# A change to a kernel

A Trainium2 kernel in Tile. Each change is traced through the code before it is run; then its result is given, and at the end why.

## The inputs

From the reference program:

~~~python
D_MODEL = 2048
BATCH = 1
SEQ = 256
DEPTH = 1
NSA_HEADS = 8
NSA_KV_GROUPS = 2
NSA_HEAD_DIM = 128
CMP_LEN = 32
CMP_STRIDE = 16
SLC_BLOCK = 64
SLC_TOPK = 8
WINDOW = 512
WIN_QBLOCK = 128
SLC_QBLOCK = 64
SSD_INNER = D_MODEL
SSD_HEAD_DIM = 64
SSD_HEADS = SSD_INNER // SSD_HEAD_DIM
SSD_GROUPS = 4
SSD_STATE = 128
SSD_CONV = 4
SSD_CHUNK = 128
RET_HEADS = 4
RET_QK_DIM = 128
RET_V_DIM = 256
RET_CHUNK = 128
D_FF = -(-8 * D_MODEL // (3 * 256)) * 256
NSA_Q = NSA_HEADS * NSA_HEAD_DIM
NSA_KV = NSA_KV_GROUPS * NSA_HEAD_DIM
SSD_BC = SSD_GROUPS * SSD_STATE
SSD_CONV_DIM = SSD_INNER + 2 * SSD_BC
RET_QK = RET_HEADS * RET_QK_DIM
RET_V = RET_HEADS * RET_V_DIM
IN_SPLITS = (NSA_Q, 6 * NSA_KV, 3 * NSA_HEADS, SSD_INNER, SSD_CONV_DIM, SSD_HEADS, 2 * RET_QK, RET_V, RET_V, 3 * D_MODEL)
D_IN = sum(IN_SPLITS)
NEG_INF = -1e30
FORCE_SCORE = 1e9
EPS = 1e-6
kernel_name = 'hybrid_nsa_ssd_retention_block'
_first_inputs = setup_inputs
_narrow_inputs = setup_inputs
~~~

The reference program's inputs, by name, type and shape:

~~~text
x: float32 [1, 256, 2048]
norm_mix: float32 [1, 2048]
w_in: float32 [1, 2048, 16952]
cmp_k_pe: float32 [1, 32, 128]
cmp_k_w1: float32 [1, 4096, 128]
cmp_k_w2: float32 [1, 128, 128]
cmp_v_pe: float32 [1, 32, 128]
cmp_v_w1: float32 [1, 4096, 128]
cmp_v_w2: float32 [1, 128, 128]
conv_w: float32 [1, 4, 3072]
conv_b: float32 [1, 3072]
dt_bias: float32 [1, 32]
a_log: float32 [1, 32]
d_skip: float32 [1, 32]
ssd_norm: float32 [1, 2048]
ret_norm: float32 [1, 4, 256]
p_nsa: float32 [1, 1024, 2048]
p_ssd: float32 [1, 2048, 2048]
p_ret: float32 [1, 1024, 2048]
w_out: float32 [1, 2048, 2048]
norm_ffn: float32 [1, 2048]
w_gate: float32 [1, 2048, 5632]
w_up: float32 [1, 2048, 5632]
w_down: float32 [1, 5632, 2048]
norm_final: float32 [2048]
~~~

## The kernel

This version passes the check below. Parts that the changes do not touch are left out, as marked.

~~~python
import math
from collections import deque
from contextlib import ExitStack
import numpy as np
import concourse.bass as bass
import concourse.tile as tile
from concourse import mybir
F32 = mybir.dt.float32
F32R = mybir.dt.float32r
AF = mybir.ActivationFunctionType
OP = mybir.AluOpType
AX = mybir.AxisListType
PSUM = bass.MemoryType.PSUM
DRAM = bass.MemoryType.DRAM
P = 128
D = 2048
S = 256
NT = 2
KD = D // P
D_FF = 5632
KF = D_FF // P
EPS = 1e-6
NEG = -1e32
O_Q, O_KV, O_Z, O_X, O_B, O_C = 0, 1024, 2584, 4632, 6680, 7192
O_RQ, O_RV, O_RG, O_MG = 7736, 8760, 9784, 10808
NSA_SLOPES = [2.0 ** -(i + 1) for i in range(8)]
NCMP = 15
NC2 = 32
CMP_LEN, CMP_STRIDE = 32, 16
def _constants():
    f = np.float32
    i = np.arange(P)
    parts = {}
    parts["ident"] = np.eye(P, dtype=f)
    tri = (i[:, None] <= i[None, :]).astype(f)
    parts["tri"] = tri
    H, Lc = 4, P
    log_g = np.log1p(-np.exp2(-5.0 - np.arange(H, dtype=np.float64)))
    diff = (i[:, None] - i[None, :]).astype(np.float64)
    dmat = np.where(diff >= 0, np.exp(np.maximum(diff, 0.0) * log_g[:, None, None]), 0.0)
    sc = P ** -0.5
    parts["dmat"] = (dmat.transpose(2, 0, 1) * sc).reshape(P, H * P).astype(f)
    q_dec = np.exp((i + 1.0)[None, :] * log_g[:, None]) * sc
    parts["qdec"] = np.broadcast_to(q_dec.reshape(1, H * P), (P, H * P)).astype(f)
    parts["kdec"] = np.exp((Lc - 1.0 - i)[:, None] * log_g[None, :]).astype(f)
    d1 = (P + i[:, None] - np.arange(2 * P)[None, :]).astype(np.float64)
    parts["dist"] = np.where(d1 >= 0, -d1, NEG).astype(f)
    pos = np.arange(S).reshape(NT, P)
    end = np.arange(NCMP) * CMP_STRIDE + CMP_LEN - 1
    dc = (pos[:, :, None] - end[None, None, :]).astype(np.float64)
    parts["dcmp"] = np.where(dc >= 0, -dc, NEG).transpose(1, 0, 2).reshape(P, NT * NCMP).astype(f)
    parts["anyc"] = (dc >= 0).any(-1).T.astype(f)
    late = ("dmat", "qdec", "kdec")
    off, packed = {}, []
    for names in ([n for n in parts if n not in late], late):
        o = 0
        for n in names:
            off[n] = (o, o + parts[n].shape[1])
            o += parts[n].shape[1]
        packed.append(np.ascontiguousarray(np.concatenate([parts[n] for n in names], axis=1)))
    return packed[0], packed[1], off
_CST, _CSTR, _COFF = _constants()
_POFF = {}
def _params(i):
    def cols(a, n):
        return np.asarray(a).reshape(n, P).T
    parts = {
        "nmix": cols(i["norm_mix"], 16),
        "nffn": cols(i["norm_ffn"], 16),
        "ssdn": cols(i["ssd_norm"], 16),
        "retn": cols(i["ret_norm"], 8),
        "convw": np.asarray(i["conv_w"])[0].reshape(4, 24, P).transpose(2, 0, 1).reshape(P, 96),
        "convb": cols(i["conv_b"], 24),
        "kpe": np.asarray(i["cmp_k_pe"])[0].T,
        "vpe": np.asarray(i["cmp_v_pe"])[0].T,
        "dtb": np.broadcast_to(np.asarray(i["dt_bias"]), (P, 32)),
        "alog": np.broadcast_to(np.asarray(i["a_log"]), (P, 32)),
        "dskip": np.broadcast_to(np.asarray(i["d_skip"]), (P, 32)),
    }
    o = 0
    for n, a in parts.items():
        _POFF[n] = (o, o + a.shape[1])
        o += a.shape[1]
    return np.ascontiguousarray(np.concatenate(list(parts.values()), axis=1))
def _build(tc, a):
    nc = tc.nc
    ctx = ExitStack()
    w_in = a["w_in"]
    def pool(name, bufs=1, side=None, space=None, waits="tile"):
        kw = {}
        if space is not None:
            kw["space"] = space
        if side is not None:
            kw["side"] = side
        if space is not DRAM:
            kw["reuse_waits"] = waits
        es = ExitStack()
        p = es.enter_context(tc.tile_pool(name=name, bufs=bufs, **kw))
        return p, es
    cp, _c = pool("const", side="right")
    ctx.enter_context(_c)
    rawp, _c = pool("raw", 4, side="right")
    ctx.enter_context(_c)
    hlp, _c = pool("hl", 4)
# ... lines 105 to 113 left out
    def act(out, in_, func, **kw):
        nc.scalar.activation(out, in_, func, **kw)
    V = nc.vector
    def aux(name="ax"):
        return xp.tile([P, 512], F32, tag="ax", name=name)
    cst = cp.tile([P, _CST.shape[1]], F32, name="cst")
    prm = cp.tile([P, a["prm"].shape[1]], F32, name="prm")
    with tc.high_priority(offset=100000):
        nc.scalar.dma_start(prm, a["prm"])
    def C(n, of=None):
        lo, hi = _COFF[n]
        return (cst if of is None else of)[:, lo:hi]
    def R(n):
        lo, hi = _POFF[n]
        return prm[:, lo:hi]
    ident = C("ident")
    tri = C("tri")
    mhalf = cp.tile([P, 8], F32, name="mhalf")
    nc.gpsimd.memset(mhalf, -0.5)
    hconv = cp.tile([P, 120], F32, name="hconv")
    def transpose(out, in_):
        n = in_.shape[0]
        nc.tensor.transpose(out, in_, ident[:n, :n])
    def rsqrt(out, in_, scale, eps):
        n = out.shape[1]
        nc.gpsimd.tensor_scalar(out, in_, scale, eps, OP.mult, OP.add)
        nc.gpsimd.tensor_tensor(out, out, mhalf[:, :n], OP.pow)
    urgent, steady, slow = deque(), deque(), deque()
    def pump():
        for q in (urgent, steady, slow):
            if q:
                try:
                    next(q[0])
                except StopIteration:
                    q.popleft()
                return
    def drain(*queues):
        for q in queues:
            while q:
                for _ in q.popleft():
                    pass
    def pause(n):
        for _ in range(n):
            yield
    def stream(xh, xl, K, w, c0, n, evac, tail=0, before=None, fine=False):
        ps = [mp.tile([P, 512], F32, tag="mp", name=f"mp{t}") for t in range(NT)]
        cnt = 0
        held = []
        for kq in range(0, K, 2):
            if before is not None:
                before(kq)
            parts = lambda kq: [slice(0, 1), slice(1, 2)] if fine and kq == 0 else [slice(0, 2)]
            raw = rawp.tile([P, 2, 512], F32, tag="raw", name="raw")
            src = w[kq * P:(kq + 2) * P, c0:c0 + n].rearrange("(k p) c -> p k c", p=P)
            wh = hlp.tile([P, 2, 512], F32R, tag="wh", name="wh")
            wl = hlp.tile([P, 2, 512], F32R, tag="wl", name="wl")
            with tc.high_priority(offset=3000):
                for ks in parts(kq):
                    nc.sync.dma_start(raw[:, ks, :n], src[:, ks, :])
                    act(wh[:, ks, :n], raw[:, ks, :n], AF.Copy)
                    V.tensor_tensor(wl[:, ks, :n], raw[:, ks, :n], wh[:, ks, :n], OP.subtract)
            if kq == K - 4:
                drain(urgent)
            held += [(kq + kk, kk, t, wh, wl) for kk in range(2) for t in range(NT)]
            if kq >= K - 2 * tail and kq < K - 2:
                continue
            if tail and kq == K - 2:
                held.sort(key=lambda e: (e[2], e[0]))
            for k, kk, t, h, l in held:
                ts = slice(t * P, (t + 1) * P)
                o = ps[t][:, :n]
                for i, (xx, ww) in enumerate(((xh, h), (xh, l), (xl, h))):
                    mm = nc.tensor.matmul(o, xx[:, k, ts], ww[:, kk, :n], start=(k == 0 and i == 0),
                                          stop=(k == K - 1 and i == 2))
                    if tail and k >= K - 2 * tail:
                        tc.keep_in_program_order(mm)
                    cnt += 1
                    if cnt % 3 == 0:
                        pump()
                if tail and k == K - 1 and t < NT - 1:
                    evac(t, ps[t][:, :n])
            held = []
        drain(urgent, steady)
        for t in range(NT - 1 if tail else 0, NT):
            evac(t, ps[t][:, :n])
    def to_features(src, c0, scale, s0, dh, dl, k0):
        for b in range(0, 4, 2):
            ps = aux("tf")
# ... lines 202 to 212 left out
    def exchange(pl, src, queue, tag="tq", bufs=1):
        tq = pl.tile([P, 4, 8, 32], F32, tag=tag, name="tq", bufs=bufs)
        st = pl.tile([P, 4, 8, 32], F32, tag="xs", name="st_x", bufs=1)
        for t in range(NT):
            V.transpose(tq.rearrange("p b (f t) q -> p t f b q", t=NT)[:, t], src[:, t, :].rearrange("p (f b q) -> p f b q", f=4, b=4))
        for x in range(4):
            for b in range(4):
                queue.dma_start(st[32 * b:32 * b + 32, x], tq[32 * x:32 * x + 32, b])
        return st
    def quarters(d, k, n):
        return d[:, k:k + n, :].rearrange("p f (t a q) -> p a (f t) q", t=NT, a=4)
    def task_exchange(pl, src, dh, dl, k0, scale=None, gap=24, **kw):
        st = exchange(pl, src, nc.gpsimd, **kw)
        yield from pause(gap)
        oh, ol = quarters(dh, k0, 4), quarters(dl, k0, 4)
        if scale is not None:
            for f in range(4):
                v = st.rearrange("p a (f t) q -> p f a (t q)", f=4)[:, f]
                V.tensor_scalar(v, v, scale[:, f:f + 1], None, OP.mult)
        act(oh, st, AF.Copy)
        V.tensor_tensor(ol, st, oh, OP.subtract)
    uh = ap_.tile([P, KD, S], F32R, tag="ah", name="uh")
    ul = ap_.tile([P, KD, S], F32R, tag="al", name="ul")
    xt_pool, xt_es = pool("xt", side="right")
    xT = xt_pool.tile([P, KD, S], F32, name="xT")
    xsq = xt_pool.tile([P, 2, S], F32, name="xsq")
    xTr = a["xT"].rearrange("(k p) t -> p k t", p=P)
    ones = cp.tile([P, 1], F32, name="ones")
    nc.gpsimd.memset(ones, 1.0)
    idle = xt_pool.tile([P, 384], F32, name="idle")
    V.memset(idle, 0.0)
    warm = cp.tile([P, 1], F32, name="warm")
    def load_x(k, queue):
        queue.dma_start(xT[:, k, :], xTr[:, k, :])
    def use_x(k):
        sv = R("nmix")[:, k:k + 1]
        act(uh[:, k, :], xT[:, k, :], AF.Copy, scale=sv)
        V.scalar_tensor_tensor(ul[:, k, :], xT[:, k, :], sv, uh[:, k, :], OP.mult, OP.subtract)
    def square_x(k):
        if k < 2:
            act(xsq[:, k, :], xT[:, k, :], AF.Square)
        else:
            act(xT[:, k, :], xT[:, k, :], AF.Square)
            V.tensor_tensor(xsq[:, k % 2, :], xsq[:, k % 2, :], xT[:, k, :], OP.add)
    rstd = cp.tile([P, 2], F32, name="rstd")
    hrstd = cp.tile([P, 2], F32, name="hrstd")
    def row_norm(ps):
        for t in range(NT):
            for i in range(2):
                nc.tensor.matmul(ps[:, t:t + 1], xsq[:, i, t * P:(t + 1) * P], ones, start=(i == 0), stop=(i == 1))
        ssq = cp.tile([P, 2], F32, name="ssq")
        V.tensor_copy(ssq, ps[:, 0:2])
        rsqrt(rstd, ssq, 1.0 / D, EPS)
        V.tensor_scalar(hrstd, rstd, 0.5, None, OP.mult)
        V.tensor_scalar(hconv[:, 0:96], R("convw"), 0.5, None, OP.mult)
        V.tensor_scalar(hconv[:, 96:120], R("convb"), 0.5, None, OP.mult)
    def proj(c0, n, evac, **kw):
        stream(uh, ul, KD, w_in, c0, n, evac, **kw)
    nyp, ny_es = pool("nsay")
    bp, b_es = pool("bigT")
    ysh = bp.tile([P, KD, S], F32R, tag="bh", name="ysh")
    ysl = bp.tile([P, KD, S], F32R, tag="bl", name="ysl")
    np1, np1_es = pool("nsa1")
    def evac_to(get, scale=None):
        box = []
        def f(t, ps):
            if not box:
                box.append(get())
            n = ps.shape[1]
            act(box[0][:, t, :n], ps, AF.Copy, scale=(rstd if scale is None else scale)[:, t:t + 1])
        f.box = box
        return f
    def conv_pair(src, c0, ch, dst):
        ps = aux("cv")
        for b in range(2):
            for t in range(NT):
                transpose(ps[:, b * S + t * P: b * S + (t + 1) * P],
                          src[:, t, c0 + b * P: c0 + (b + 1) * P])
                yield
        for b in range(2):
            c = ch + b
            pv = ps[:, b * S:(b + 1) * S]
            d = dst[:, b, :]
            act(d, pv, AF.Identity, scale=hconv[:, 72 + c:73 + c], bias=hconv[:, 96 + c:97 + c])
            for j in range(1, 4):
                wj = hconv[:, (3 - j) * 24 + c:(3 - j) * 24 + c + 1]
                V.scalar_tensor_tensor(d[:, j:], pv[:, :S - j], wj, d[:, j:], OP.mult, OP.add)
        th = sp_.tile([P, 2, S], F32, tag="th", name="th", bufs=2)
        act(th, dst, AF.Tanh)
        V.scalar_tensor_tensor(dst, th, 1.0, dst, OP.add, OP.mult)
    HN = 1056
    hpieces = ((0, 512), (512, 256), (768, 288))
    hps = [[(mp if c == 0 else xp).tile([P, 512], F32, tag="mp" if c == 0 else "ax", name="hp") for _ in range(NT)]
           for c in range(3)]
    with tc.high_priority(offset=90000):
# ... lines 308 to 313 left out
    for k in range(KD):
        raw = xt_pool.tile([P, HN], F32, tag="hraw", name="hraw", bufs=5)
        wh = xt_pool.tile([P, HN], F32R, tag="hwh", name="hwh", bufs=3)
        wl = xt_pool.tile([P, HN], F32R, tag="hwl", name="hwl", bufs=3)
        with tc.high_priority(offset=3000):
# ... lines 319 to 333 left out
        for c, (c0, n) in enumerate(hpieces):
# ... lines 335 to 345 left out
    bt = sp_.tile([P, NT, 512], F32, tag="t4a", name="bt")
    ct = sp_.tile([P, NT, 544], F32, tag="t4b", name="ct")
# ... lines 348 to 350 left out
        c0, n = hpieces[c]
        for t in range(NT):
            act(ct[:, t, c0 - 512:c0 - 512 + n], hps[c][t][:, 0:n], AF.Copy, scale=rstd[:, t:t + 1])
    bc = sp_.tile([P, 8, S], F32, name="bc")
    btok = sp_.tile([P, 4, P], F32, name="btok")
    sm = sp_.tile([P, 10, 64], F32, name="sm")
    def task_b():
        yield from pause(4)
        for c in range(0, 4, 2):
            yield from conv_pair(bt, c * P, 16 + c, bc[:, c:c + 2, :])
        yield from pause(10)
        ps = aux("bk")
        for g in range(4):
            transpose(ps[:, g * P:(g + 1) * P], bc[:, g, 0:P])
            yield
        act(btok, ps.rearrange("p (g n) -> p g n", g=4), AF.Copy)
    steady.append(task_b())
    steady.append(conv_pair(ct, 0, 20, bc[:, 4:6, :]))
    def s64(i):
        return sm[:, i, :]
    def s3(i):
        return sm[:, i, :].rearrange("p (t h) -> p t h", t=NT)
# ... lines 373 to 375 left out
    adram = dp.tile([32, NT, P], F32, name="adram")
    def task_dt():
# ... lines 378 to 393 left out
        ps = aux("acum")
# ... lines 395 to 400 left out
        act_t = sp_.tile([32, NT, P], F32, name="act_t")
# ... lines 402 to 406 left out
    def h8(v):
        return v.rearrange("p (h q) -> p h q", h=8)
    def b64(v):
        return v.unsqueeze(2).broadcast_to([P, 8, 64])
    erows, ys, zs = {}, {}, {}
    def task_decay(g):
        hs = slice(8 * g, 8 * g + 8)
        erow = erows[g] = sp_.tile([P, 8, NT, P], F32, tag="e8", name="erow", bufs=2)
# ... lines 415 to 417 left out
        ps = aux("cb")
# ... lines 419 to 422 left out
        cbm = sp_.tile([P, NT, P], F32, tag="cbm", name="cbm")
# ... lines 424 to 442 left out
    def task_x(g, xg):
        hs = slice(8 * g, 8 * g + 8)
        erow = erows[g]
        xc = sp_.tile([P, 4, S], F32, tag="xc", name="xc")
# ... lines 447 to 449 left out
        xdt = sp_.tile([P, NT, 512], F32, tag="xdt", name="xdt")
        y = ys[g] = sp_.tile([P, NT, 512], F32, tag="y", name="y")
        xw = sp_.tile([P, 512], F32, tag="xw", name="xw")
# ... lines 453 to 462 left out
        ps = aux("st")
        nc.tensor.matmul(ps, btok[:, g, :], xw, start=True, stop=True)
        yield
        prev = sp_.tile([P, 512], F32, tag="prev", name="prev")
# ... lines 467 to 474 left out
        ps = aux("yo")
        nc.tensor.matmul(ps, bc[:, 4 + g, P:S], prev, start=True, stop=True)
        yield
        yo = sp_.tile([P, 512], F32, tag="prev", name="yo")
        V.tensor_tensor(h8(yo), h8(ps), b64(eac[:, hs]), OP.mult)
        V.tensor_tensor(y[:, 1, :], y[:, 1, :], yo, OP.add)
    def task_z(g, zg):
        y = ys[g]
        sq = sp_.tile([P, 4], F32, tag="sq", name="sq")
        for t in range(NT):
            th = sp_.tile([P, 512], F32, tag="th", name="thz", bufs=2)
            act(th, zg[:, t, :], AF.Tanh)
            V.scalar_tensor_tensor(zg[:, t, :], th, 1.0, zg[:, t, :], OP.add, OP.mult)
            V.tensor_tensor(y[:, t, :], y[:, t, :], zg[:, t, :], OP.mult)
            act(zg[:, t, :], y[:, t, :], AF.Square, accum_out=sq[:, t:t + 1])
        rsqrt(sq[:, 2:4], sq[:, 0:2], 1.0 / 512, EPS)
        for t in range(NT):
            V.tensor_scalar(y[:, t, :], y[:, t, :], sq[:, 2 + t:3 + t], None, OP.mult)
        yield from task_exchange(sp_, y, ysh, ysl, 4 * g, R("ssdn")[:, 4 * g:4 * g + 4])
    for g in range(4):
        steady.append(task_decay(g))
        ev = evac_to(lambda: sp_.tile([P, NT, 512], F32, tag="t4a", name="xg"))
        proj(O_X + 512 * g, 512, ev)
        steady.append(task_x(g, ev.box[0]))
        ev = evac_to(lambda: sp_.tile([P, NT, 512], F32, tag="t4b", name="zg"), hrstd)
        proj(O_Z + 512 * g, 512, ev)
        steady.append(task_z(g, ev.box[0]))
    n4 = lambda nm: (lambda: np1.tile([P, NT, 512], F32, tag="n4", name=nm, bufs=2))
# ... lines 503 to 505 left out
    s_es.close()
    mpool, m_es = pool("merge", side="right")
    merged = mpool.tile([P, NT, D], F32, name="merged")
    ynh = nyp.tile([P, 8, S], F32R, name="ynh")
    ynl = nyp.tile([P, 8, S], F32R, name="ynl")
    gp, g_es = pool("mgate", side="right")
    np2, np2_es = pool("nsa2", side="right")
    kTh = np2.tile([P, 2, 2, S], F32R, name="kTh")
    kTl = np2.tile([P, 2, 2, S], F32R, name="kTl")
    vth = np2.tile([P, NT, 2, S], F32R, name="vth")
    vtl = np2.tile([P, NT, 2, S], F32R, name="vtl")
    gates = np2.tile([P, NT, 24], F32, name="gates")
    blk = {}
    for b in range(2):
        blk[b] = np2.tile([P, CMP_LEN, NC2], F32, tag="bp", name=f"blk{b}", bufs=2)
    kch = np2.tile([P, NC2], F32R, name="kch")
    kcl = np2.tile([P, NC2], F32R, name="kcl")
    vch = np2.tile([NCMP, 2, P], F32R, name="vch")
    vcl = np2.tile([NCMP, 2, P], F32R, name="vcl")
    def split(dh, dl, src):
        act(dh, src, AF.Copy)
        V.tensor_tensor(dl, src, dh, OP.subtract)
    def mm3(out, lh, ll, rh, rl, start=True, stop=True):
        nc.tensor.matmul(out, lh, rh, start=start, stop=False)
        yield
        nc.tensor.matmul(out, lh, rl, start=False, stop=False)
        yield
        nc.tensor.matmul(out, ll, rh, start=False, stop=stop)
        yield
    def task_blocks():
        yield from pause(3)
        for b, nm in ((0, "kpe"), (1, "vpe")):
            nc.gpsimd.memset(blk[b].rearrange("p l (g n) -> p l g n", g=2)[:, :, :, NCMP:16], 0.0)
            ps = aux("kc")
            for g in range(2):
                for t in range(NT):
                    transpose(ps[:, g * S + t * P:g * S + (t + 1) * P],
                              kc[:, t, b * S + g * P:b * S + (g + 1) * P])
                    yield
            for g in range(2):
                pv = ps[:, g * S:(g + 1) * S]
                win = bass.AP(tensor=pv.tensor, offset=pv.offset,
                              ap=[list(pv.ap[0]), [1, CMP_LEN], [CMP_STRIDE, NCMP]])
                V.tensor_tensor(blk[b][:, :, g * 16:g * 16 + NCMP], win,
                                R(nm).unsqueeze(2).broadcast_to([P, CMP_LEN, NCMP]), OP.add)
    def task_compress():
        for b, nm in ((0, "k"), (1, "v")):
            w1 = a[f"cmp_{nm}_w1"].rearrange("(l d) e -> d l e", d=P)
            w2 = np2.tile([P, P], F32, tag="w2", name="w2", bufs=2)
            nc.gpsimd.dma_start(w2, a[f"cmp_{nm}_w2"])
            ps = aux("c1")
            for q in range(4):
                wq = np2.tile([P, 8, P], F32, tag="w1", name="wq", bufs=2)
                nc.gpsimd.dma_start(wq, w1[:, 8 * q:8 * q + 8, :])
                for l in range(8):
                    nc.tensor.matmul(ps[:, 0:NC2], wq[:, l, :], blk[b][:, 8 * q + l, :],
                                     start=(q == 0 and l == 0), stop=(q == 3 and l == 7))
                    yield
            u = np2.tile([P, 4, NC2], F32, tag="gelu", name="u")
            act(u[:, 0, :], ps[:, 0:NC2], AF.Copy)
            V.tensor_tensor(u[:, 1, :], u[:, 0, :], u[:, 0, :], OP.mult)
            V.tensor_scalar(u[:, 1, :], u[:, 1, :], 0.044715, 1.0, OP.mult, OP.add)
            V.tensor_tensor(u[:, 1, :], u[:, 1, :], u[:, 0, :], OP.mult)
            act(u[:, 2, :], u[:, 1, :], AF.Tanh, scale=math.sqrt(2.0 / math.pi))
            V.tensor_scalar(u[:, 2, :], u[:, 2, :], 1.0, 0.5, OP.add, OP.mult)
            V.tensor_tensor(u[:, 3, :], u[:, 2, :], u[:, 0, :], OP.mult)
            yield from pause(8)
            ps = aux("c2")
            if b == 0:
                nc.tensor.matmul(ps[:, 0:NC2], w2, u[:, 3, :], start=True, stop=True)
                yield
                split(kch, kcl, ps[:, 0:NC2])
            else:
                for g in range(2):
                    nc.tensor.matmul(ps[0:NCMP, g * P:(g + 1) * P], u[:, 3, g * 16:g * 16 + NCMP], w2,
                                     start=True, stop=True)
                    yield
                split(vch, vcl, ps[0:NCMP, 0:S].rearrange("p (g d) -> p g d", g=2))
    def task_keys(src, sl):
        yield from pause(3)
        ps = aux("kt")
        for g in range(2):
            for t in range(NT):
                transpose(ps[:, g * S + t * P:g * S + (t + 1) * P], src[:, t, g * P:(g + 1) * P])
                yield
        split(kTh[:, :, sl, :], kTl[:, :, sl, :], ps.rearrange("p (g k) -> p g k", g=2))
    steady.append(task_blocks())
    box = {}
    def evac_v(t, b, ps):
        act(vth[:, t, b, :], ps, AF.Copy, scale=rstd[:, t:t + 1])
        V.scalar_tensor_tensor(vtl[:, t, b, :], ps, rstd[:, t:t + 1], vth[:, t, b, :], OP.mult, OP.subtract)
    def evac_ks(t, ps):
        if t == 0:
            box["ks"] = n4("ks")()
        act(box["ks"][:, t, 0:S], ps[:, 0:S], AF.Copy, scale=rstd[:, t:t + 1])
        evac_v(t, 0, ps[:, S:2 * S])
    proj(O_KV + 512, 512, evac_ks)
# ... lines 603 to 607 left out
    def evac_vw(t, ps):
        evac_v(t, 1, ps[:, 0:S])
        act(gates[:, t, :], ps[:, S:S + 24], AF.Tanh, scale=hrstd[:, t:t + 1])
        V.tensor_scalar(gates[:, t, :], gates[:, t, :], 1.0, 0.5, OP.add, OP.mult)
    proj(O_KV + 1280, 280, evac_vw)
    qT = {}
    def task_q(g, q):
        qT[g] = [np2.tile([P, 4, S], F32R, tag=n, name=n) for n in ("qTh", "qTl")]
        yield from pause(3)
        for jp in range(2):
            ps = aux("qt")
            for j in range(2):
                for t in range(NT):
                    transpose(ps[:, j * S + t * P:j * S + (t + 1) * P],
                              q[:, t, (2 * jp + j) * P:(2 * jp + j + 1) * P])
                    yield
            pv = ps.rearrange("p (j q) -> p j q", j=2)
            js = slice(2 * jp, 2 * jp + 2)
            act(qT[g][0][:, js, :], pv, AF.Copy, scale=P ** -0.5)
            V.scalar_tensor_tensor(qT[g][1][:, js, :], pv, P ** -0.5, qT[g][0][:, js, :], OP.mult, OP.subtract)
    def task_attend(g, t):
        nk = (t + 1) * P
        qs = slice(t * P, (t + 1) * P)
        gt = gates[:, t, 12 * g:12 * g + 12].rearrange("p (j b) -> p j b", j=4)
        st = np2.tile([P, 4, 12], F32, tag="st", name="st", bufs=2)
        mx, sm_, fa = st[:, :, 0:3], st[:, :, 3:6], st[:, :, 6:9]
        pc = np2.tile([P, 4, 16], F32, tag="pc", name="pc", bufs=2)
        pcv = pc[:, :, 0:NCMP]
        psc = aux("sc")
        for j in range(4):
            yield from mm3(psc[:, j * 16:(j + 1) * 16], qT[g][0][:, j, qs], qT[g][1][:, j, qs],
                           kch[:, g * 16:(g + 1) * 16], kcl[:, g * 16:(g + 1) * 16])
        pts = []
        for j in range(4):
            h = 4 * g + j
            V.scalar_tensor_tensor(pc[:, j, 0:NCMP], C("dcmp")[:, t * NCMP:(t + 1) * NCMP], NSA_SLOPES[h],
                                   psc[:, j * 16:j * 16 + NCMP], OP.mult, OP.add)
            if j % 2 == 0:
                pt = np2.tile([P, 2, 2, S], F32, tag="w1", name="pt", bufs=2)
                pts.append(pt)
            ps = aux("ss")
            yield from mm3(ps[:, 0:2 * nk], qT[g][0][:, j, qs], qT[g][1][:, j, qs],
                           kTh[:, g, :, 0:nk], kTl[:, g, :, 0:nk])
            dist = C("dist")[:, S - nk:S]
            V.scalar_tensor_tensor(pt[:, j % 2, :, 0:nk], dist.unsqueeze(1).broadcast_to([P, 2, nk]), NSA_SLOPES[h],
                                   ps[:, 0:2 * nk].rearrange("p (b k) -> p b k", b=2), OP.mult, OP.add)
        V.tensor_reduce(mx[:, :, 0], pcv, AX.X, OP.max, negate=True)
        for i in range(2):
            V.tensor_reduce(mx[:, 2 * i:2 * i + 2, 1:3], pts[i][:, :, :, 0:nk], AX.X, OP.max, negate=True)
        for j in range(4):
            act(pc[:, j, 0:NCMP], pc[:, j, 0:NCMP], AF.Exp, bias=mx[:, j, 0:1], accum_out=sm_[:, j, 0:1])
            for b in range(2):
                v = pts[j // 2][:, j % 2, b, 0:nk]
                act(v, v, AF.Exp, bias=mx[:, j, b + 1:b + 2], accum_out=sm_[:, j, b + 1:b + 2])
        V.reciprocal(fa, sm_)
        V.tensor_tensor(fa, fa, gt, OP.mult)
        V.tensor_scalar(fa[:, :, 0], fa[:, :, 0], C("anyc")[:, t:t + 1], None, OP.mult)
        V.tensor_tensor(pcv, pcv, fa[:, :, 0].unsqueeze(2).broadcast_to([P, 4, NCMP]), OP.mult)
        for i in range(2):
            v = pts[i][:, :, :, 0:nk]
            V.tensor_tensor(v, v, fa[:, 2 * i:2 * i + 2, 1:3].unsqueeze(3).broadcast_to([P, 2, 2, nk]), OP.mult)
        yield from pause(24)
        yps = aux("ny")
        ps = aux("pcT")
        for j in range(4):
            transpose(ps[0:NCMP, j * P:(j + 1) * P], pc[:, j, 0:NCMP])
            yield
        pT = np2.tile([P, 2, 512], F32R, tag="bp", name="pcT", bufs=2)
        split(pT[0:NCMP, 0, :], pT[0:NCMP, 1, :], ps[0:NCMP, :])
        todo = [(vch[:, g, :], vcl[:, g, :], pT[0:NCMP, 0, :], pT[0:NCMP, 1, :])]
        for b in range(2):
            for kb in range(t + 1):
                ps = aux("pT")
                for j in range(4):
                    transpose(ps[:, j * P:(j + 1) * P], pts[j // 2][:, j % 2, b, kb * P:(kb + 1) * P])
                    yield
                pT = np2.tile([P, 2, 512], F32R, tag="bp", name="pT", bufs=2)
                split(pT[:, 0, :], pT[:, 1, :], ps)
                yield from mm3(yps, *todo.pop(), start=(b == 0 and kb == 0), stop=False)
                gs = slice(g * P, (g + 1) * P)
                todo.append((vth[:, kb, b, gs], vtl[:, kb, b, gs], pT[:, 0, :], pT[:, 1, :]))
        yield from pause(3)
        yield from mm3(yps, *todo.pop(), start=False, stop=True)
        yv = yps.rearrange("p (j q) -> p j q", j=4)
        split(ynh[:, 4 * g:4 * g + 4, qs], ynl[:, 4 * g:4 * g + 4, qs], yv)
    def nsa_queries(g):
        ev = evac_to(n4("q"))
        proj(O_Q + 512 * g, 512, ev)
        steady.append(task_q(g, ev.box[0]))
        for t in range(NT):
            slow.append(task_attend(g, t))
    nsa_queries(0)
    def merge(b, yh, yl, K, w, after=None, chunks=range(4)):
        for c in chunks:
            cs = slice(c * 512, (c + 1) * 512)
            box = []
            def ev_gate(t, ps):
                if not box:
                    box.append(gp.tile([P, NT, 512], F32, tag="gt", name="gt"))
                act(box[0][:, t, :], ps, AF.Tanh, scale=hrstd[:, t:t + 1])
            proj(O_MG + b * D + c * 512, 512, ev_gate)
            gt = box[0]
            def ev_p(t, ps):
                if b == 1:
                    V.scalar_tensor_tensor(merged[:, t, cs], gt[:, t, :], 1.0, ps, OP.add, OP.mult)
                else:
                    V.scalar_tensor_tensor(gt[:, t, :], gt[:, t, :], 1.0, ps, OP.add, OP.mult)
                    nc.gpsimd.tensor_tensor(merged[:, t, cs], merged[:, t, cs], gt[:, t, :], OP.add)
            stream(yh, yl, K, w, c * 512, 512, ev_p)
            if after is not None:
                after(c)
    merge(1, ysh, ysl, KD, a["p_ssd"], chunks=(0,))
# ... lines 720 to 727 left out
    yrh = ryp.tile([P, 8, S], F32R, name="yrh")
    yrl = ryp.tile([P, 8, S], F32R, name="yrl")
    rp, r_es = pool("ret")
    cstr = rp.tile([P, _CSTR.shape[1]], F32, name="cstr")
    nc.gpsimd.dma_start(cstr, a["cstr"])
    rqT = rp.tile([P, 4, S], F32, name="rqT")
    rkT = rp.tile([P, 4, S], F32, name="rkT")
    qdT = rp.tile([P, 4, P], F32, name="qdT")
    kd = rp.tile([P, 4, P], F32, name="kd")
    rv = rp.tile([P, NT, 1024], F32, name="rv")
    rg = rp.tile([P, NT, 1024], F32, name="rg")
    yy = rp.tile([P, NT, 1024], F32, name="yy")
    rq = rp.tile([P, NT, 512], F32, tag="r4", name="rq", bufs=2)
    rk = rp.tile([P, NT, 512], F32, tag="r4", name="rk", bufs=2)
# ... lines 742 to 758 left out
    def task_ret(heads):
        yield from pause(3)
        for h in heads:
# ... lines 762 to 767 left out
            sT = rp.tile([P, NT, P], F32, tag="sT", name="sT", bufs=2)
# ... lines 769 to 773 left out
            rprev = rp.tile([P, 256], F32, tag="rprev", name="rprev", bufs=2)
# ... lines 775 to 783 left out
            bn = rp.tile([P, NT, 10], F32, tag="bn", name="bn", bufs=2)
# ... lines 785 to 790 left out
    def task_rg(c):
        cs = slice(c * 512, (c + 1) * 512)
        for t in range(NT):
            th = rp.tile([P, 512], F32, tag="rth", name="rth", bufs=2)
            act(th, rg[:, t, cs], AF.Tanh)
            V.scalar_tensor_tensor(rg[:, t, cs], th, 1.0, rg[:, t, cs], OP.add, OP.mult)
            V.tensor_tensor(yy[:, t, cs], yy[:, t, cs], rg[:, t, cs], OP.mult)
        yield from task_exchange(rp, yy[:, :, cs], yrh, yrl, 4 * c, R("retn")[:, 4 * c:4 * c + 4])
# ... lines 799 to 811 left out
    mh = mtp.tile([P, KD, S], F32R, name="mh")
    ml = mtp.tile([P, KD, S], F32R, name="ml")
# ... lines 814 to 830 left out
    fh = ap_.tile([P, KD, S], F32R, tag="ah", name="fh")
    fl = ap_.tile([P, KD, S], F32R, tag="al", name="fl")
    sq2 = cp.tile([P, NT, 4], F32, name="sq2")
    r2 = cp.tile([P, 3, NT], F32, name="r2")
    xres = a["x"].rearrange("(t p) c -> p t c", p=P)
    box = {}
    def open_x2():
        g_es.close()
        m_es.close()
        x2p, box["x2es"] = pool("x2", side="right")
        box["x2"] = x2p.tile([P, NT, D], F32, name="x2")
        for c in range(4):
            nc.gpsimd.dma_start(box["x2"][:, :, c * 512:(c + 1) * 512], xres[:, :, c * 512:(c + 1) * 512])
        box["tmp"], box["tmpes"] = pool("ftmp", side="right")
    def task_f(c):
        if c < 3:
            yield from pause(2)
            yield from task_exchange(box["tmp"], box["x2"][:, :, c * 512:(c + 1) * 512], fh, fl, c * 4,
                                     R("nffn")[:, 4 * c:4 * c + 4], tag="hb", bufs=2)
        else:
            yield from pause(4)
            yield from to_features(box["x2"], c * 512, R("nffn"), c * 4, fh, fl, c * 4)
    for c in range(4):
        cs = slice(c * 512, (c + 1) * 512)
        def ev_o(t, ps):
            if c == 0 and t == 0:
                open_x2()
            x2 = box["x2"]
            V.scalar_tensor_tensor(x2[:, t, cs], ps, 0.5, x2[:, t, cs], OP.mult, OP.add)
            jk = box["tmp"].tile([P, 512], F32, tag="jk", name="jk", bufs=2)
            act(jk, x2[:, t, cs], AF.Square, accum_out=sq2[:, t, c:c + 1])
# ... lines 862 to 872 left out
    hh = hp_.tile([P, KF, S], F32R, name="hh")
    hl = hp_.tile([P, KF, S], F32R, name="hl")
    def task_hidden(hb, i):
        yield from pause(2)
        yield from task_exchange(tmp_p, hb, hh, hl, 4 * i, tag="hb", bufs=2)
    for i in range(11):
        hbox = []
        def ev_g(t, ps):
            if not hbox:
                hbox.append(tmp_p.tile([P, NT, 512], F32, tag="hb", name="hb", bufs=2))
            th = tmp_p.tile([P, 512], F32, tag="jk", name="fth", bufs=2)
            act(th, ps, AF.Tanh, scale=r2[:, 1, t:t + 1])
            V.scalar_tensor_tensor(hbox[0][:, t, :], th, 1.0, ps, OP.add, OP.mult)
        stream(fh, fl, KD, a["w_gate"], i * 512, 512, ev_g)
        hb = hbox[0]
        def ev_u(t, ps):
            V.scalar_tensor_tensor(hb[:, t, :], hb[:, t, :], r2[:, 2, t:t + 1], ps, OP.mult, OP.mult)
        stream(fh, fl, KD, a["w_up"], i * 512, 512, ev_u)
        urgent.append(task_hidden(hb, i))
    nfb = ap_.tile([P, D], F32, tag="ah", name="nfb")
    nc.gpsimd.dma_start(nfb, a["norm_final"].broadcast_to([P, D]))
    sq3 = cp.tile([P, NT, 4], F32, name="sq3")
    r3 = cp.tile([P, NT], F32, name="r3")
    outr = a["out"].rearrange("(t p) c -> p t c", p=P)
    for c in range(4):
        cs = slice(c * 512, (c + 1) * 512)
        def ev_d(t, ps):
            xv, rc = x2[:, t, cs], r3[:, t:t + 1]
            jk = tmp_p.tile([P, 512], F32, tag="jk", name="jk3", bufs=2)
            if c < 3:
# ... lines 903 to 905 left out
                if c == 2:
                    V.tensor_reduce(rc, sq3[:, t, 0:3], AX.X, OP.add)
                    V.tensor_scalar(rc, rc, 1.0 / D, EPS, OP.mult, OP.add)
                return
            with tc.high_priority(offset=6000):
                for i in range(2):
                    hs = slice(i * 256, (i + 1) * 256)
                    V.tensor_tensor(xv[:, hs], xv[:, hs], ps[:, hs], OP.add)
                    act(jk[:, hs], xv[:, hs], AF.Square, accum_out=sq3[:, t, 2 + i:3 + i])
                V.tensor_tensor(sq3[:, t, 2:3], sq3[:, t, 2:3], sq3[:, t, 3:4], OP.add)
                V.scalar_tensor_tensor(rc, sq3[:, t, 2:3], 1.0 / D, rc, OP.mult, OP.add)
                nc.gpsimd.tensor_tensor(rc, rc, mhalf[:, 0:1], OP.pow)
                for q in range(4):
                    qs = slice(q * 512, (q + 1) * 512)
                    if q == 3:
                        V.scalar_tensor_tensor(x2[:, t, qs], x2[:, t, qs], rc, nfb[:, qs], OP.mult, OP.mult)
                    elif q == 1:
                        act(x2[:, t, qs], x2[:, t, qs], AF.Copy, scale=rc)
                    else:
                        V.tensor_scalar(x2[:, t, qs], x2[:, t, qs], rc, None, OP.mult)
                    (nc.scalar if q == 1 else nc.sync).dma_start(outr[:, t, qs], x2[:, t, qs])
        stream(hh, hl, KF, a["w_down"], c * 512, 512, ev_d, tail=3 if c == 3 else 0)
    h_es.close()
    tmp_es.close()
    x2_es.close()
    ctx.close()
def _arrays(i):
    i = {k: np.asarray(v) for k, v in i.items()}
    arr = {"x": i["x"][0], "xT": i["x"][0].T, "prm": _params(i), "cst": _CST, "cstr": _CSTR, "norm_final": i["norm_final"].reshape(1, D)}
    for n in ("w_in", "cmp_k_w1", "cmp_k_w2", "cmp_v_w1", "cmp_v_w2", "p_nsa", "p_ssd", "p_ret",
              "w_out", "w_gate", "w_up", "w_down"):
        arr[n] = i[n][0]
    return {n: np.ascontiguousarray(v) for n, v in arr.items()}
def kernel(**inputs):
    import concourse.bacc as bacc
# ... lines 941 to 943 left out
    for n, v in _arrays(inputs).items():
        arrays[f"in_{n}_dram"] = v
        aps[n] = nc.dram_tensor(f"in_{n}_dram", v.shape, mybir.dt.from_np(v.dtype), kind="ExternalInput").ap()
    aps["out"] = nc.dram_tensor("out_0_dram", (S, D), F32, kind="ExternalOutput").ap()
    with tile.TileContext(nc, schedule_with_timeline_sim=True) as tc:
        _build(tc, aps)
    r = run_bass_kernel_spmd(nc, [arrays], core_ids=[0])
    return np.asarray(r.results[0]["out_0_dram"]).reshape(1, S, D)
~~~

## The check

Each version is built for the chip and then run in the instruction-level simulator with its race detector on. The run must end, and the outputs must be finite and agree with the reference within bounds. A version can fail by a data race, a semaphore race, a deadlock, NaN or inf, wrong values, a read of memory that it has not written, or a refusal by the build. The simulator fills memory that was never written with NaN and refuses most reads of bytes that still belong to an earlier tile. Tile gives a tile its slot at its first write; tiles of one tag take their slots in the order in which the code first writes them, while other ready work may be reordered; a deadlock over slots is found when the kernel is built.

## Change 1, to the kernel above

~~~diff
--- before.py
+++ after.py
@@ -44,22 +44,25 @@
     parts["qdec"] = np.broadcast_to(q_dec.reshape(1, H * P), (P, H * P)).astype(f)
     parts["kdec"] = np.exp((Lc - 1.0 - i)[:, None] * log_g[None, :]).astype(f)
     d1 = (P + i[:, None] - np.arange(2 * P)[None, :]).astype(np.float64)
-    parts["dist"] = np.where(d1 >= 0, -d1, NEG).astype(f)
+    dist = np.where(d1 >= 0, -d1, NEG)
     pos = np.arange(S).reshape(NT, P)
     end = np.arange(NCMP) * CMP_STRIDE + CMP_LEN - 1
     dc = (pos[:, :, None] - end[None, None, :]).astype(np.float64)
-    parts["dcmp"] = np.where(dc >= 0, -dc, NEG).transpose(1, 0, 2).reshape(P, NT * NCMP).astype(f)
+    dcmp = np.concatenate([np.where(dc >= 0, -dc, NEG), np.full((NT, P, 1), NEG)], axis=2)
+    parts["dist0"] = np.concatenate([dist[:, P:], dcmp[0], dist[:, P:]], axis=1).astype(f)
+    parts["dist1"] = np.concatenate([dist[:, P:], dist[:, :P], dcmp[1], dist], axis=1).astype(f)
     parts["anyc"] = (dc >= 0).any(-1).T.astype(f)
     late = ("dmat", "qdec", "kdec")
+    nsa = ("dist0", "dist1", "anyc")
     off, packed = {}, []
-    for names in ([n for n in parts if n not in late], late):
+    for names in ([n for n in parts if n not in late + nsa], late, nsa):
         o = 0
         for n in names:
             off[n] = (o, o + parts[n].shape[1])
             o += parts[n].shape[1]
         packed.append(np.ascontiguousarray(np.concatenate([parts[n] for n in names], axis=1)))
-    return packed[0], packed[1], off
-_CST, _CSTR, _COFF = _constants()
+    return (*packed, off)
+_CST, _CSTR, _CSTN, _COFF = _constants()
 _POFF = {}
 def _params(i):
     def cols(a, n):
@@ -269,6 +272,7 @@
     def proj(c0, n, evac, **kw):
         stream(uh, ul, KD, w_in, c0, n, evac, **kw)
     nyp, ny_es = pool("nsay")
+    cbst = [nyp.tile([P, CMP_LEN // 2, P], F32R, tag=f"yn{i}", name=f"cbst{i}") for i in range(2)]
     bp, b_es = pool("bigT")
     ysh = bp.tile([P, KD, S], F32R, tag="bh", name="ysh")
     ysl = bp.tile([P, KD, S], F32R, tag="bl", name="ysl")
@@ -506,22 +510,26 @@
     s_es.close()
     mpool, m_es = pool("merge", side="right")
     merged = mpool.tile([P, NT, D], F32, name="merged")
-    ynh = nyp.tile([P, 8, S], F32R, name="ynh")
-    ynl = nyp.tile([P, 8, S], F32R, name="ynl")
     gp, g_es = pool("mgate", side="right")
     np2, np2_es = pool("nsa2", side="right")
-    kTh = np2.tile([P, 2, 2, S], F32R, name="kTh")
-    kTl = np2.tile([P, 2, 2, S], F32R, name="kTl")
+    NK = 2 * S + 16
+    kTh = np2.tile([P, 2, NK], F32R, name="kTh")
+    kTl = np2.tile([P, 2, NK], F32R, name="kTl")
     vth = np2.tile([P, NT, 2, S], F32R, name="vth")
     vtl = np2.tile([P, NT, 2, S], F32R, name="vtl")
     gates = np2.tile([P, NT, 24], F32, name="gates")
     blk = {}
     for b in range(2):
         blk[b] = np2.tile([P, CMP_LEN, NC2], F32, tag="bp", name=f"blk{b}", bufs=2)
-    kch = np2.tile([P, NC2], F32R, name="kch")
-    kcl = np2.tile([P, NC2], F32R, name="kcl")
-    vch = np2.tile([NCMP, 2, P], F32R, name="vch")
-    vcl = np2.tile([NCMP, 2, P], F32R, name="vcl")
+    vch = np2.tile([P, 2, P], F32R, name="vch")
+    vcl = np2.tile([P, 2, P], F32R, name="vcl")
+    cstn = np2.tile([P, _CSTN.shape[1]], F32, name="cstn")
+    nc.gpsimd.dma_start(cstn, a["cstn"])
+    pcz = np2.tile([P, 4, P], F32, name="pcz")
+    cscr = np2.tile([P, 2, NK], F32, tag="w1", name="cscr", bufs=2).rearrange("p a b -> p (a b)")
+    hs, w2, uz = (cscr[:, i * S:(i + 1) * S].rearrange("p (b e) -> p b e", b=2) for i in range(3))
+    u = cscr[:, 3 * S:4 * S].rearrange("p (i n) -> p i n", i=4)
+    fold = cscr[:, 4 * S:4 * S + NC2]
     def split(dh, dl, src):
         act(dh, src, AF.Copy)
         V.tensor_tensor(dl, src, dh, OP.subtract)
@@ -548,39 +556,62 @@
                               ap=[list(pv.ap[0]), [1, CMP_LEN], [CMP_STRIDE, NCMP]])
                 V.tensor_tensor(blk[b][:, :, g * 16:g * 16 + NCMP], win,
                                 R(nm).unsqueeze(2).broadcast_to([P, CMP_LEN, NCMP]), OP.add)
+            for i in range(2):
+                v = blk[b][:, 16 * i:16 * i + 16, :]
+                h = cbst[i][:, :, 64 * b:64 * b + NC2]
+                act(h, v, AF.Copy)
+                V.tensor_tensor(cbst[i][:, :, 64 * b + NC2:64 * b + 2 * NC2], v, h, OP.subtract)
+        for z in (uz, pcz):
+            nc.gpsimd.memset(z, 0.0)
+        V.tensor_tensor(fold[0:64, :], ident[0:64, 0:NC2], ident[0:64, NC2:2 * NC2], OP.add)
+        V.tensor_tensor(fold[64:P, :], ident[64:P, 64:64 + NC2], ident[64:P, 64 + NC2:P], OP.add)
     def task_compress():
+        w1 = [a[f"cmp_{nm}_w1"].rearrange("(l d) e -> d l e", d=P) for nm in ("k", "v")]
         for b, nm in ((0, "k"), (1, "v")):
-            w1 = a[f"cmp_{nm}_w1"].rearrange("(l d) e -> d l e", d=P)
-            w2 = np2.tile([P, P], F32, tag="w2", name="w2", bufs=2)
-            nc.gpsimd.dma_start(w2, a[f"cmp_{nm}_w2"])
-            ps = aux("c1")
-            for q in range(4):
-                wq = np2.tile([P, 8, P], F32, tag="w1", name="wq", bufs=2)
-                nc.gpsimd.dma_start(wq, w1[:, 8 * q:8 * q + 8, :])
-                for l in range(8):
-                    nc.tensor.matmul(ps[:, 0:NC2], wq[:, l, :], blk[b][:, 8 * q + l, :],
-                                     start=(q == 0 and l == 0), stop=(q == 3 and l == 7))
+            nc.gpsimd.dma_start(w2[:, b, :], a[f"cmp_{nm}_w2"])
+        ps = aux("c1")
+        for q in range(8):
+            raw = rawp.tile([P, 4, 2, P], F32, tag="raw", name="craw")
+            wh = hlp.tile([P, 4, 2 * P], F32R, tag="wh", name="cwh")
+            wl = hlp.tile([P, 4, 2 * P], F32R, tag="wl", name="cwl")
+            rv_ = raw.rearrange("p l b e -> p l (b e)")
+            with tc.high_priority(offset=2000):
+                for b in range(2):
+                    nc.sync.dma_start(raw[:, :, b, :], w1[b][:, 4 * q:4 * q + 4, :])
+                act(wh, rv_, AF.Copy)
+                V.tensor_tensor(wl, rv_, wh, OP.subtract)
+            yield from pause(5)
+            for l in range(4):
+                for i, ww in enumerate((wh, wl)):
+                    nc.tensor.matmul(ps[:, 0:2 * P], cbst[q // 4][:, (4 * q + l) % 16, :], ww[:, l, :],
+                                     start=(q == 0 and l == 0 and i == 0), stop=(q == 7 and l == 3 and i == 1))
                     yield
-            u = np2.tile([P, 4, NC2], F32, tag="gelu", name="u")
-            act(u[:, 0, :], ps[:, 0:NC2], AF.Copy)
-            V.tensor_tensor(u[:, 1, :], u[:, 0, :], u[:, 0, :], OP.mult)
-            V.tensor_scalar(u[:, 1, :], u[:, 1, :], 0.044715, 1.0, OP.mult, OP.add)
-            V.tensor_tensor(u[:, 1, :], u[:, 1, :], u[:, 0, :], OP.mult)
-            act(u[:, 2, :], u[:, 1, :], AF.Tanh, scale=math.sqrt(2.0 / math.pi))
-            V.tensor_scalar(u[:, 2, :], u[:, 2, :], 1.0, 0.5, OP.add, OP.mult)
-            V.tensor_tensor(u[:, 3, :], u[:, 2, :], u[:, 0, :], OP.mult)
-            yield from pause(8)
-            ps = aux("c2")
-            if b == 0:
-                nc.tensor.matmul(ps[:, 0:NC2], w2, u[:, 3, :], start=True, stop=True)
-                yield
-                split(kch, kcl, ps[:, 0:NC2])
-            else:
-                for g in range(2):
-                    nc.tensor.matmul(ps[0:NCMP, g * P:(g + 1) * P], u[:, 3, g * 16:g * 16 + NCMP], w2,
-                                     start=True, stop=True)
-                    yield
-                split(vch, vcl, ps[0:NCMP, 0:S].rearrange("p (g d) -> p g d", g=2))
+        act(hs, ps[:, 0:2 * P].rearrange("p (b e) -> p b e", b=2), AF.Copy)
+        yield from pause(4)
+        pf = [aux("cf") for _ in range(2)]
+        for b in range(2):
+            r = slice(64 * b, 64 * b + 64)
+            nc.tensor.matmul(pf[b][:, 0:NC2], hs[r, b, :], fold[r, :], start=True, stop=True)
+            yield
+        for b in range(2):
+            act(u[:, 0, b * NC2:(b + 1) * NC2], pf[b][:, 0:NC2], AF.Copy)
+        V.tensor_tensor(u[:, 1, :], u[:, 0, :], u[:, 0, :], OP.mult)
+        V.tensor_scalar(u[:, 1, :], u[:, 1, :], 0.044715, 1.0, OP.mult, OP.add)
+        V.tensor_tensor(u[:, 1, :], u[:, 1, :], u[:, 0, :], OP.mult)
+        act(u[:, 2, :], u[:, 1, :], AF.Tanh, scale=math.sqrt(2.0 / math.pi))
+        V.tensor_scalar(u[:, 2, :], u[:, 2, :], 1.0, 0.5, OP.add, OP.mult)
+        V.tensor_tensor(u[:, 3, 0:NC2], u[:, 2, 0:NC2], u[:, 0, 0:NC2], OP.mult)
+        gn = lambda i: u[:, i, NC2:].rearrange("p (g n) -> p g n", g=2)
+        V.tensor_tensor(uz[:, :, 0:16], gn(2), gn(0), OP.mult)
+        yield from pause(8)
+        ps = aux("c2")
+        nc.tensor.matmul(ps[:, 0:NC2], w2[:, 0, :], u[:, 3, 0:NC2], start=True, stop=True)
+        yield
+        for g in range(2):
+            nc.tensor.matmul(ps[:, P + g * P:P + (g + 1) * P], uz[:, g, :], w2[:, 1, :], start=True, stop=True)
+            yield
+        split(kTh[:, :, S:S + 16], kTl[:, :, S:S + 16], ps[:, 0:NC2].rearrange("p (g n) -> p g n", g=2))
+        split(vch, vcl, ps[:, P:P + S].rearrange("p (g d) -> p g d", g=2))
     def task_keys(src, sl):
         yield from pause(3)
         ps = aux("kt")
@@ -588,7 +619,13 @@
             for t in range(NT):
                 transpose(ps[:, g * S + t * P:g * S + (t + 1) * P], src[:, t, g * P:(g + 1) * P])
                 yield
-        split(kTh[:, :, sl, :], kTl[:, :, sl, :], ps.rearrange("p (g k) -> p g k", g=2))
+        pv = ps.rearrange("p (g k) -> p g k", g=2)
+        if sl == 0:
+            for i in range(2):
+                o, v = slice(i * P, (i + 1) * P), pv[:, :, (1 - i) * P:(2 - i) * P]
+                split(kTh[:, :, o], kTl[:, :, o], v)
+        else:
+            split(kTh[:, :, S + 16:NK], kTl[:, :, S + 16:NK], pv)
     steady.append(task_blocks())
     box = {}
     def evac_v(t, b, ps):
@@ -631,55 +668,58 @@
         gt = gates[:, t, 12 * g:12 * g + 12].rearrange("p (j b) -> p j b", j=4)
         st = np2.tile([P, 4, 12], F32, tag="st", name="st", bufs=2)
         mx, sm_, fa = st[:, :, 0:3], st[:, :, 3:6], st[:, :, 6:9]
-        pc = np2.tile([P, 4, 16], F32, tag="pc", name="pc", bufs=2)
-        pcv = pc[:, :, 0:NCMP]
-        psc = aux("sc")
-        for j in range(4):
-            yield from mm3(psc[:, j * 16:(j + 1) * 16], qT[g][0][:, j, qs], qT[g][1][:, j, qs],
-                           kch[:, g * 16:(g + 1) * 16], kcl[:, g * 16:(g + 1) * 16])
+        lo, dist = (P, C("dist0", cstn)) if t == 0 else (0, C("dist1", cstn))
+        cols = ((0, 2 * P + 16),) if t == 0 else ((0, S + 16), (S + 16, NK))
         pts = []
         for j in range(4):
             h = 4 * g + j
-            V.scalar_tensor_tensor(pc[:, j, 0:NCMP], C("dcmp")[:, t * NCMP:(t + 1) * NCMP], NSA_SLOPES[h],
-                                   psc[:, j * 16:j * 16 + NCMP], OP.mult, OP.add)
             if j % 2 == 0:
-                pt = np2.tile([P, 2, 2, S], F32, tag="w1", name="pt", bufs=2)
+                pt = np2.tile([P, 2, NK], F32, tag="w1", name="pt", bufs=2)
                 pts.append(pt)
-            ps = aux("ss")
-            yield from mm3(ps[:, 0:2 * nk], qT[g][0][:, j, qs], qT[g][1][:, j, qs],
-                           kTh[:, g, :, 0:nk], kTl[:, g, :, 0:nk])
-            dist = C("dist")[:, S - nk:S]
-            V.scalar_tensor_tensor(pt[:, j % 2, :, 0:nk], dist.unsqueeze(1).broadcast_to([P, 2, nk]), NSA_SLOPES[h],
-                                   ps[:, 0:2 * nk].rearrange("p (b k) -> p b k", b=2), OP.mult, OP.add)
-        V.tensor_reduce(mx[:, :, 0], pcv, AX.X, OP.max, negate=True)
+            for c0, c1 in cols:
+                ps = aux("ss")
+                yield from mm3(ps[:, 0:c1 - c0], qT[g][0][:, j, qs], qT[g][1][:, j, qs],
+                               kTh[:, g, lo + c0:lo + c1], kTl[:, g, lo + c0:lo + c1])
+                V.scalar_tensor_tensor(pt[:, j % 2, c0:c1], dist[:, c0:c1], NSA_SLOPES[h], ps[:, 0:c1 - c0],
+                                       OP.mult, OP.add)
+        def wide(i, j=None):
+            v = pts[i]
+            ap = [list(v.ap[0]), [NK, 2], [nk + 16, 2], [1, nk]]
+            w = bass.AP(tensor=v.tensor, offset=v.offset, ap=ap)
+            return w if j is None else w[:, j]
         for i in range(2):
-            V.tensor_reduce(mx[:, 2 * i:2 * i + 2, 1:3], pts[i][:, :, :, 0:nk], AX.X, OP.max, negate=True)
+            V.tensor_reduce(mx[:, 2 * i:2 * i + 2, 0], pts[i][:, :, nk:nk + 16], AX.X, OP.max, negate=True)
+            V.tensor_reduce(mx[:, 2 * i:2 * i + 2, 1:3], wide(i), AX.X, OP.max, negate=True)
         for j in range(4):
-            act(pc[:, j, 0:NCMP], pc[:, j, 0:NCMP], AF.Exp, bias=mx[:, j, 0:1], accum_out=sm_[:, j, 0:1])
+            v = pts[j // 2][:, j % 2, nk:nk + 16]
+            act(v, v, AF.Exp, bias=mx[:, j, 0:1], accum_out=sm_[:, j, 0:1])
             for b in range(2):
-                v = pts[j // 2][:, j % 2, b, 0:nk]
+                v = pts[j // 2][:, j % 2, b * (nk + 16):b * (nk + 16) + nk]
                 act(v, v, AF.Exp, bias=mx[:, j, b + 1:b + 2], accum_out=sm_[:, j, b + 1:b + 2])
         V.reciprocal(fa, sm_)
         V.tensor_tensor(fa, fa, gt, OP.mult)
-        V.tensor_scalar(fa[:, :, 0], fa[:, :, 0], C("anyc")[:, t:t + 1], None, OP.mult)
-        V.tensor_tensor(pcv, pcv, fa[:, :, 0].unsqueeze(2).broadcast_to([P, 4, NCMP]), OP.mult)
+        V.tensor_scalar(fa[:, :, 0], fa[:, :, 0], C("anyc", cstn)[:, t:t + 1], None, OP.mult)
+        pc = pcz
         for i in range(2):
-            v = pts[i][:, :, :, 0:nk]
-            V.tensor_tensor(v, v, fa[:, 2 * i:2 * i + 2, 1:3].unsqueeze(3).broadcast_to([P, 2, 2, nk]), OP.mult)
+            js = slice(2 * i, 2 * i + 2)
+            V.tensor_tensor(pc[:, js, 0:16], pts[i][:, :, nk:nk + 16],
+                            fa[:, js, 0].unsqueeze(2).broadcast_to([P, 2, 16]), OP.mult)
+            V.tensor_tensor(wide(i), wide(i), fa[:, js, 1:3].unsqueeze(3).broadcast_to([P, 2, 2, nk]), OP.mult)
         yield from pause(24)
         yps = aux("ny")
         ps = aux("pcT")
         for j in range(4):
-            transpose(ps[0:NCMP, j * P:(j + 1) * P], pc[:, j, 0:NCMP])
+            transpose(ps[:, j * P:(j + 1) * P], pc[:, j, :])
             yield
         pT = np2.tile([P, 2, 512], F32R, tag="bp", name="pcT", bufs=2)
-        split(pT[0:NCMP, 0, :], pT[0:NCMP, 1, :], ps[0:NCMP, :])
-        todo = [(vch[:, g, :], vcl[:, g, :], pT[0:NCMP, 0, :], pT[0:NCMP, 1, :])]
+        split(pT[:, 0, :], pT[:, 1, :], ps)
+        todo = [(vch[:, g, :], vcl[:, g, :], pT[:, 0, :], pT[:, 1, :])]
         for b in range(2):
             for kb in range(t + 1):
                 ps = aux("pT")
                 for j in range(4):
-                    transpose(ps[:, j * P:(j + 1) * P], pts[j // 2][:, j % 2, b, kb * P:(kb + 1) * P])
+                    c0 = nk + 16 + kb * P if b == 1 else ((1 - kb) * P if t == 1 else 0)
+                    transpose(ps[:, j * P:(j + 1) * P], pts[j // 2][:, j % 2, c0:c0 + P])
                     yield
                 pT = np2.tile([P, 2, 512], F32R, tag="bp", name="pT", bufs=2)
                 split(pT[:, 0, :], pT[:, 1, :], ps)
@@ -696,6 +736,8 @@
         steady.append(task_q(g, ev.box[0]))
         for t in range(NT):
             slow.append(task_attend(g, t))
+    ynh = nyp.tile([P, 8, S], F32R, tag="yn0", name="ynh")
+    ynl = nyp.tile([P, 8, S], F32R, tag="yn1", name="ynl")
     nsa_queries(0)
     def merge(b, yh, yl, K, w, after=None, chunks=range(4)):
         for c in chunks:
@@ -931,7 +973,7 @@
     ctx.close()
 def _arrays(i):
     i = {k: np.asarray(v) for k, v in i.items()}
-    arr = {"x": i["x"][0], "xT": i["x"][0].T, "prm": _params(i), "cst": _CST, "cstr": _CSTR, "norm_final": i["norm_final"].reshape(1, D)}
+    arr = {"x": i["x"][0], "xT": i["x"][0].T, "prm": _params(i), "cst": _CST, "cstr": _CSTR, "cstn": _CSTN, "norm_final": i["norm_final"].reshape(1, D)}
     for n in ("w_in", "cmp_k_w1", "cmp_k_w2", "cmp_v_w1", "cmp_v_w2", "p_nsa", "p_ssd", "p_ret",
               "w_out", "w_gate", "w_up", "w_down"):
         arr[n] = i[n][0]
~~~

### Trace

1. The diff, hunk by hunk.
- Constants: `dist` and `dcmp` become `dist0` (272 columns) and `dist1` (528 columns), packed with `anyc` into `_CSTN`.
- `cbst[0..1]`: [P,16,128] F32R in pool `nsay`, tags yn0 and yn1.
- `kTh` and `kTl` become [P,2,528]. `vch` and `vcl` grow to 128 partitions. New tiles are `cstn`, `pcz` and `cscr` (tag w1, bufs=2), with views `hs`, `w2`, `uz`, `u`, `fold`.
- `task_blocks`: fills `cbst`, zeroes `uz` and `pcz`, builds `fold`.
- `task_compress`: rewritten on tags raw, wh, wl; PSUM tiles c1, two cf, c2.
- `task_keys`: new column placement.
- `task_attend`: merged score layout, hand-built `wide`, `pcz`.
- `ynh` and `ynl` move to tags yn0 and yn1.
- `_arrays` gains `cstn`.

2. Do the constants match the key layout? `kTh` columns are: 0:128 slot-0 keys of tokens 128..255, 128:256 tokens 0..127 (`(1 - i) * P`), 256:272 compressed keys, 272:528 slot-1 keys.
- For t=0, lo=128 and the read is 128:400: tokens 0..127, compressed, window tokens 0..127. `dist0` is [causal, dcmp[0], causal], since `dist[:, P:]` has d1 = i − j. These match.
- For t=1, 0:272 and 272:528 are read. `dist1` is [causal for 128..255, full for 0..127, dcmp[1], dist], 128+128+16+256 = 528.
- The transposes for b=0, t=1 use c0 = (1−kb)·128, so kb=0 takes columns 128:256, tokens 0..127, paired with `vth[:, 0, 0]`. For b=1, c0 = nk+16+kb·128, the window start. The indices agree.

3. Is `wide` in bounds? For t=1 the last element is 528+272+255 = 1055, inside 1056. For t=0 it reads 0:128 and 144:272 of each half, all written by `c0:c1 = 0:272`. Every later step stays within the row, so the partition comes from dim 0 alone.

4. Is the 16th compressed column harmless? `blk` column 15 is memset to 0, so the hidden value is 0, gelu gives 0, and the key is 0. The mask there is NEG·slope, finite. For rows with no valid block, all 16 scores are equal, Exp gives 1, the sum is 16, and `anyc` zeroes the factor. No NaN arises. `uz` columns 16:128 and `pcz` columns 16:128 are zero, so the padded contraction adds nothing.

5. The compress arithmetic. `cbst[i]` columns are k-hi 0:32, k-lo 32:64, v-hi 64:96, v-lo 96:128, all written over b=0,1. The output [128,256] has rows of these four kinds against columns (k weights, v weights). `hs[0:64,0]` and `hs[64:128,1]` pick the matching blocks, and `fold` adds hi and lo rows. Index `(4q+l)%16` of `cbst[q//4]` is l-position 4q+l: q=0 gives 0..3, q=4 gives 0..3 of tile 1, q=7 gives 12..15. The two fold matmuls sit on different row tiles and write separate `cf` tiles, hence separate banks. In c2, three `start=True` matmuls share one bank. The Trainium skill, "PSUM — Partial Sum Buffer", states that such a flag clears bits and not data, and none of these accumulates. The values hold.

6. Does `cscr` fit and leave tag w1 usable? Views end at 4·256+32 = 1056, its exact size. It is first written in `task_blocks` (`memset(uz)`) and last read by the c2 matmuls. The first `pt` takes the other slot, and the second `pt` waits for the release of `cscr`. The first `pt` itself needs `kTh[:, :, 256:272]` from compress, so `cscr` is already finished. This presumes compress is traced before attend; the queueing lines 603 to 607 are left out.

7. Tags yn0 and yn1 with one slot each: `cbst` is written in `task_blocks`, read in compress, then `ynh` and `ynl` are first written at the end of `task_attend`, which depends on compress. Both are 8192 bytes per partition (16·128·4 and 8·256·4). No cycle forms there.

8. Sharing raw, wh and wl between compress and `stream`. Each compress trip writes `craw`, `cwh`, `cwl` (4096 bytes each, the existing size), then yields 5+8 times, and each yield is one pump after three stream matmuls. A stream trip has 12 matmuls, so 4 pumps. With no other task queued ahead of it, trip q therefore spans 13 pumps, about 3.25 stream trips. Pool `hl` has 4 slots per tag. While `cwh` stays live, the stream allocates further `wh` tiles, but each is released by its own matmuls, which do not depend on compress. A stream tile written before `cwh` has its matmuls traced within the same trip. At most `cwh` plus one or two stream tiles are needed at once. Trips q=0, 4 and 7 behave alike, and no slot cycle follows.

9. PSUM tag `ax`: compress holds c1 until `act(hs, ...)`, then two cf tiles, then c2. The slot count of `xp` is in lines 105 to 113, left out. The head phase keeps four `ax` tiles (`hps[1]`, `hps[2]`), which indicates room for two cf tiles.

10. Name reuse. The change binds `hs, w2, uz` and `u` at the level of `_build`. `task_decay`, `task_x` and `ev_d` assign their own local `hs`. Does any enclosing-scope statement rebind these names before compress runs? The printed lines show none; `hs` inside `ev_d` is local. `task_compress` no longer assigns `w2` or `u`, so it reads the outer views. `h` and `v` in `task_blocks` are local. `task_attend` reads `ynh` late, after its new definition.

11. Operand legality. The two `fold` instructions take both inputs from `ident` at the same start partition (0, then 64), which the Trainium skill, "VectorE: DVE Perf Modes", requires of two SBUF inputs. The fold matmul for b=1 has `hs` and `fold` both starting at partition 64 with K=64. GpSimd memsets target F32 SBUF tiles. The DMAs into `raw`, `w2` and `cstn` are F32 to F32, without a cast. The compress matmuls pair F32R `cbst` with F32R `wh`/`wl`; fold and c2 pair F32 with F32.

12. `pcz` is one tile for all four attend tasks. The slow queue runs them one after another, so the transposes of one task are traced before the next task's write, and the tile dependencies order them.

13. Space in `nsa2`: `cstn` adds 802·4 = 3208 bytes, `pcz` 2048, tag w1 256, `kT` 256; `w2` (1024), `gelu` (512), `pc` (512), `kch`/`kcl` (256) go. Net growth is about 3.5 KiB. `cst` shrinks by 288·4 = 1152 bytes. Pool `nsay` still holds 16 KiB and was already opened before the SSD phase. The total cannot be formed from the printed lines.

14. Weighing. No fault follows from the printed lines. The open risks are SBUF space, about 2.3 KiB net, and a slot cycle depending on unseen pool sizes and queueing. The riskiest new access is the second `pt` taking the w1 slot of `cscr`; it is closed by `split(kTh[:, :, S:S + 16], ...)`, which every score matmul depends on, together with the `uz` matmuls that precede it. The forecast is a pass.

Verdict before the run: it passes the check (chance of passing: 66 in 100).

### Result

The version passed the check. It also gave the right result on a Trainium2 chip.

## Why change 1 passed

A near version failed with a data race:

~~~text
PsumBankConflict: PSUM bank conflict (core 0): PE WRITE(cf_3627) and the earlier PE WRITE(cf_3627) both use PSUM bank 6, partitions 0-31, and nothing orders them: the earlier instruction is PE instruction #1923 and engine PE is only synchronized with PE instructions through #1907. PSUM collision: two Tensor Engine matmuls from different row tiles (stationary operands at SBUF partitions 0 and 64, tiling mode 64x128) write the same PSUM bank quadrant (partitions 0-127 and 0-127) without ordering. The PE array runs different row tiles of one tiling mode concurrently; on trn2 this is NRT error 1004 (PSUM_COLLISION) at 4 or more fp32 columns per matmul and silently wrong sums at 1-2 columns.
[cut]
~~~

From that version to this one:

~~~diff
--- before.py
+++ after.py
@@ -589,10 +589,11 @@
         act(hs, ps[:, 0:2 * P].rearrange("p (b e) -> p b e", b=2), AF.Copy)
         yield from pause(4)
-        ps = aux("cf")
+        pf = [aux("cf") for _ in range(2)]
         for b in range(2):
             r = slice(64 * b, 64 * b + 64)
-            nc.tensor.matmul(ps[:, b * NC2:(b + 1) * NC2], hs[r, b, :], fold[r, :], start=True, stop=True)
-            yield
-        act(u[:, 0, :], ps[:, 0:2 * NC2], AF.Copy)
+            nc.tensor.matmul(pf[b][:, 0:NC2], hs[r, b, :], fold[r, :], start=True, stop=True)
+            yield
+        for b in range(2):
+            act(u[:, 0, b * NC2:(b + 1) * NC2], pf[b][:, 0:NC2], AF.Copy)
         V.tensor_tensor(u[:, 1, :], u[:, 0, :], u[:, 0, :], OP.mult)
         V.tensor_scalar(u[:, 1, :], u[:, 1, :], 0.044715, 1.0, OP.mult, OP.add)
~~~

The most fragile place is the pair of fold matmuls in `task_compress`. With `r = slice(64 * b, 64 * b + 64)`, the stationary operand `hs[r, b, :]` starts at partition 0 for b=0 and at partition 64 for b=1. These are two row tiles, and each writes all 128 output partitions.

The Trainium skill, "PSUM — Partial Sum Buffer", states that different row tiles may not use one bank at the same time, and that software must keep them apart. The message adds that such tiles run concurrently and give error 1004 at 4 or more fp32 columns; these matmuls write 32.

The near version had one tile, `ps = aux("cf")`, written at `ps[:, b * NC2:(b + 1) * NC2]`. Columns 0:32 and 32:64 are disjoint but lie in one bank. The message names that pair: two PE writes to `cf_3627` in bank 6, stationary operands at partitions 0 and 64, unordered.

The line `pf = [aux("cf") for _ in range(2)]` gives each row tile its own [P, 512] F32 tile, a full 2 KiB bank. Each tile stays live until its copy into `u[:, 0, ...]`. While both are live they occupy different banks, and a slot is handed on only after that copy, which follows the earlier matmul. The three c2 matmuls share a bank, but all contract over 128 partitions from partition 0, so they are not different row tiles.

The trace in hindsight. Step 5 decided it: the fold matmuls sit on different row tiles and write separate `cf` tiles, hence separate banks.

Step 13 says "`cst` shrinks by 288·4 = 1152 bytes". The removed columns are `dist` 256, `dcmp` 30 and `anyc` 2, which is 288, so that holds. Its `nsa2` terms also hold: 5768 − 2304 = 3464 bytes, with `vch` and `vcl` unchanged per partition. That is 3.4 KiB, slightly under the "about 3.5 KiB" of the step. Step 14 is false in one clause: not every score matmul depends on `split(kTh[:, :, S:S + 16], ...)`. For t=1 the piece `(S + 16, NK)` reads columns 272:528 only. The conclusion stands, because the first piece written into each `pt` reads columns 128:400 or 0:272, and both include 256:272.

Steps 6, 8 and 9 rested on left-out lines: the queueing of `task_compress` and the slot count of `xp`. The pass settles both open doubts, SBUF space and a slot cycle.

To carry over. When a change adds matmuls whose stationary operands start at different partitions with K below 128, check that each row tile writes its own PSUM tile. Disjoint columns of one bank do not keep them apart.
